# A change to a kernel

A Trainium2 kernel in Tile. Each change is traced through the code before it is run; then its result is given, and at the end why.

## The inputs

From the reference program:

~~~python
D_MODEL = 1024
BATCH = 1
SEQ = 512
DEPTH = 4
DEC_BATCH = 8
DEC_SEQ = 1
PAST_LEN = 512
PAGE_SIZE = 128
N_MIXERS = 3
N_A = (DEPTH + 2) // 3
N_B = (DEPTH + 1) // 3
N_C = DEPTH // 3
NSA_HEADS = 16
NSA_KV_HEADS = 4
NSA_GROUP = NSA_HEADS // NSA_KV_HEADS
HEAD_DIM = D_MODEL // NSA_HEADS
Q_WIDTH = NSA_HEADS * HEAD_DIM
KV_WIDTH = NSA_KV_HEADS * HEAD_DIM
NSA_IN = Q_WIDTH + 6 * KV_WIDTH + 3 * NSA_HEADS
CMP_LEN = 32
CMP_STRIDE = 16
SLC_BLOCK = 64
TOP_N = 16
WINDOW = 512
Q_BLOCK = 128
FORCE_BONUS = 1e3
ATTN_SCALE = HEAD_DIM ** -0.5
NEG_INF = -1e30
GMLP_WIDTH = D_MODEL
GMLP_GROUPS = 8
GMLP_GROUP_DIM = GMLP_WIDTH // GMLP_GROUPS
GMLP_CHUNK = 128
HGRN_EXPAND = 128
HGRN_HEADS = D_MODEL // HGRN_EXPAND
HGRN_DK = HGRN_EXPAND
HGRN_DV = D_MODEL // HGRN_HEADS
HGRN_WIDTH = HGRN_HEADS * HGRN_DK
HGRN_CHUNK = 64
FFN_HIDDEN = ((8 * D_MODEL + 3 * 256 - 1) // (3 * 256)) * 256
DEEPNORM_ALPHA = (2 * DEPTH) ** 0.25
DEEPNORM_BETA = (8 * DEPTH) ** -0.25
~~~

The reference program's inputs, by name, type and shape:

~~~text
x_prompt: float32 [1, 512, 1024]
x_sample: float32 [8, 1, 1024]
cache_cmp_kv: float32 [2, 40, 128, 2, 4, 64]
cache_slc_kv: float32 [2, 40, 128, 2, 4, 64]
cache_win_kv: float32 [2, 8, 512, 2, 4, 64]
state_hgrn: float32 [1, 8, 8, 128, 128]
page_table: int32 [8, 4]
ln_gain: float32 [4, 2, 1024]
ln_bias: float32 [4, 2, 1024]
ffn_w_in: float32 [4, 1024, 5632]
ffn_w_out: float32 [4, 2816, 1024]
nsa_w_in: float32 [2, 1024, 2608]
nsa_b_gate: float32 [2, 48]
nsa_w_cmp: float32 [2, 2, 32, 64, 64]
nsa_pe_cmp: float32 [2, 2, 32, 64]
nsa_w_out: float32 [2, 1024, 1024]
gmlp_w_in: float32 [1, 1024, 2048]
gmlp_b_in: float32 [1, 2048]
gmlp_ln_v: float32 [1, 2, 1024]
gmlp_w_sp: float32 [1, 8, 128, 128]
gmlp_b_sp: float32 [1, 8, 128]
gmlp_w_out: float32 [1, 1024, 1024]
hgrn_w_in: float32 [1, 1024, 4096]
hgrn_lb_logits: float32 [4, 1024]
hgrn_norm_gain: float32 [1, 128]
hgrn_w_out: float32 [1, 1024, 1024]
~~~

## The kernel

This version passes the check below. Parts that the changes do not touch are left out, as marked.

~~~python
from contextlib import ExitStack
import concourse.bass as bass
import concourse.tile as tile
from concourse import mybir
from concourse._compat import with_exitstack
FT = mybir.dt.float32
FR = mybir.dt.float32r
I32 = mybir.dt.int32
AF = mybir.ActivationFunctionType
OP = mybir.AluOpType
AX = mybir.AxisListType
DEPTH = 4
TP, TS = 512, 8
T = TP + TS
HS = ((0, 256), (256, 520))
ALPHA = (2 * DEPTH) ** 0.25
EPS = 1e-5
CH = (8, 7, 7)
NFF = sum(CH)
SLOTS = 38
LAG = 3
PVLAG = 2
DEFER = 0
AHEAD = 3
LN_EXP, SIGMOID, GELU, SILU = 6, 2, 10, 18
def chain(*gs):
    for g in gs:
        yield from g
def alternate(*gs):
    live = list(gs)
    while live:
        for x in list(live):
            try:
                next(x)
                yield
            except StopIteration:
                live.remove(x)
def wait(n):
    for _ in range(n):
        yield
def step(g, n):
    for _ in range(n):
        next(g, None)
def run(g):
    for _ in g:
        pass
class Weights:
    def __init__(self, net):
        self.net, self.nc = net, net.nc
        self.src, self.raw, self.hl = [], {}, {}
        self.nd = self.ncv = 0
        self.rawn, self.ahead = 3, 2
    def plan(self, aps):
        i0 = len(self.src)
        self.src += aps
        return list(range(i0, len(self.src)))
    def _dma(self):
        ap = self.src[self.nd]
        t = self.net.flat(FT)
        self.nc.sync.dma_start(t[:, :ap.shape[1]], ap)
        self.raw[self.nd] = t
        self.nd += 1
    def _conv(self):
        i = self.ncv
        while self.nd <= i:
            self._dma()
        n = self.src[i].shape[1]
        r = self.raw.pop(i)
        h, l = self.net.flat(FR), self.net.flat(FR)
        c = (n // 256) * 128
        for a, b in ((0, c), (c, n)):
            self.nc.scalar.copy(h[:, a:b], r[:, a:b])
            self.nc.vector.tensor_sub(l[:, a:b], r[:, a:b], h[:, a:b].bitcast(FT))
        self.hl[i] = (h, l)
        self.ncv += 1
    def need(self, i):
        lim = min(len(self.src), i + 1 + self.ahead)
        while self.ncv < lim:
            self._conv()
        while self.nd < min(len(self.src), self.ncv + self.rawn):
            self._dma()
        return self.hl[i]
    def done(self, i):
        del self.hl[i]
class Split:
    def __init__(self, net):
        self.net, self.h, self.l = net, {}, {}
        self.pend = {}
    def pair(self, j):
        if j not in self.h:
            self.h[j], self.l[j] = self.net.slot(FR), self.net.slot(FR)
        return self.h[j], self.l[j]
    def put(self, k, c0, c1, src):
        h, l = self.pair(k // 2)
        self.net.split(h[:, k % 2, c0:c1], l[:, k % 2, c0:c1], src)
    def put2(self, j, c0, c1, src):
        h, l = self.pair(j)
        self.net.split(h[:, :, c0:c1], l[:, :, c0:c1], src)
    def get(self, k, c0, c1):
        if c0 in self.pend:
            run(self.pend.pop(c0))
        return self.h[k // 2][:, k % 2, c0:c1], self.l[k // 2][:, k % 2, c0:c1]
class Net:
    def __init__(self, ctx, tc, a):
        self.tc, self.nc, self.a = tc, tc.nc, a
        self.cp = ctx.enter_context(tc.tile_pool(name="cp", bufs=1))
        self.gp = ctx.enter_context(tc.tile_pool(name="gp", bufs=SLOTS))
        self.sm = ctx.enter_context(tc.tile_pool(name="sm", bufs=2))
        self.pp = ctx.enter_context(tc.tile_pool(name="pp", bufs=8, space=bass.MemoryType.PSUM))
        self.W = Weights(self)
        self.x = self.cp.tile([128, 8, T], FT, name="x")
        self.X = Split(self)
        self.par = []
        self.tab = None
    def ps(self):
        return self.pp.tile([128, 512], FT, name="ps", tag="ps")
    def slot(self, dt=FT):
        return self.gp.tile([128, 2, 528], dt, name="g", tag="g")
    def flat(self, dt=FT):
        return self.slot(dt).rearrange("p a b -> p (a b)")
    def small(self, name, n, bufs=1, dt=FT):
        return self.sm.tile([128, n], dt, name=name, tag=name, bufs=bufs)
    def row(self):
        return self.sm.tile([128, 264], FT, name="row", tag="row", bufs=8)
    def setup(self):
        nc, a = self.nc, self.a
        for h in range(2):
            c0, c1 = HS[h]
            nc.scalar.dma_start(self.x[:, :, c0:c1], a["xT"][:, :, c0:c1])
        self.ones = self.cp.tile([128, 128], FT, name="ones")
        nc.gpsimd.memset(self.ones, 1.0 / 1024)
        self.ones8 = self.cp.tile([128, 128], FT, name="ones8")
        nc.gpsimd.memset(self.ones8, 1.0 / 128)
        self.eps = self.cp.tile([128, 1], FT, name="eps")
        nc.gpsimd.memset(self.eps, EPS)
        self.ident = self.cp.tile([128, 128], FT, name="ident")
        nc.scalar.dma_start(self.ident, a["ident"])
        gb = self.cp.tile([128, 9, 2, 8], FT, name="lngb")
        nc.scalar.dma_start(gb, a["ln_gb"])
        self.gb = gb
        self.gn = self.cp.tile([128, 9, 8], FT, name="lngn")
        nc.gpsimd.tensor_scalar(self.gn, gb[:, :, 0, :], -0.5, None, op0=OP.mult)
        for h in range(2):
            c0, c1 = HS[h]
            for j in range(4):
                self.X.put2(j, c0, c1, self.x[:, 2 * j:2 * j + 2, c0:c1])
    def split(self, h, l, src):
        self.nc.scalar.copy(h, src)
        self.nc.vector.tensor_sub(l, src, h.bitcast(FT))
    def spawn(self, g, rate=1.0):
        self.par.append([g, rate, 0.0])
        return g
    def tick(self):
        for x in list(self.par):
            x[2] += x[1]
            while x[2] >= 1:
                x[2] -= 1
                try:
                    next(x[0])
                except StopIteration:
                    self.par.remove(x)
                    break
    def drain(self):
        while self.par:
            self.tick()
    def mm(self, unit, nk, R, half):
        nc = self.nc
        H, L = self.W.need(unit)
        c0, c1 = HS[half]
        n = c1 - c0
        p = self.ps()
        for k in range(nk):
            s = slice(k * 128, k * 128 + 128)
            a, b = R.get(k, c0, c1)
            nc.tensor.matmul(p[:, :n], H[:, s], a, start=k == 0, stop=False)
            nc.tensor.matmul(p[:, :n], L[:, s], a, start=False, stop=False)
            nc.tensor.matmul(p[:, :n], H[:, s], b, start=False, stop=k == nk - 1)
            if k % 2:
                self.tick()
        return p
    @staticmethod
    def order(n, first, last):
        o = [(i, 0) for i in range(first)] + [(i, 1) for i in range(first)]
        for i in range(first, n - last):
            o += [(i, 0), (i, 1)]
        return o + [(i, 0) for i in range(n - last, n)] + [(i, 1) for i in range(n - last, n)]
    def ln(self, half, li, sums, pair, out):
        nc = self.nc
        c0, c1 = HS[half]
        n = c1 - c0
        yield
        pm = self.ps()
        nc.tensor.matmul(pm[:, :n], self.ones, sums[:, :n], start=True, stop=True)
        yield
        q, sq = [], []
        for j in range(4):
            xs = pair(j, c0, c1)
            if j % 2 == 0:
                sq.append(self.flat()[:, :4 * n].rearrange("p (b t) -> p b t", b=4))
            nc.vector.tensor_sub(xs, xs, pm[:, None, :n].to_broadcast([128, 2, n]))
            nc.scalar.activation(sq[-1][:, 2 * (j % 2):2 * (j % 2) + 2], xs, AF.Square)
            if j % 2:
                yield
        for j in range(2):
            q.append(self.row())
            nc.vector.tensor_reduce(q[-1][:, :n], sq[j].rearrange("p b t -> p t b"), op=OP.add, axis=AX.X)
            yield
        yield
        pv = self.ps()
        for i in range(2):
            nc.tensor.matmul(pv[:, :n], self.ones, q[i][:, :n], start=i == 0, stop=i == 1)
        y = self.row()[:, :n]
        yield
        self.guess([y], [pv[:, :n]])
        yield
        self.newton([y], [pv[:, :n]])
        for j in range(4):
            xs = pair(j, c0, c1)
            nc.vector.tensor_mul(xs, xs, y[:, None, :].to_broadcast([128, 2, n]))
            for k in (0, 1):
                kk = 2 * j + k
                nc.gpsimd.tensor_scalar(xs[:, k], xs[:, k], self.gn[:, li, kk:kk + 1],
                                        self.gb[:, li, 1, kk:kk + 1], op0=OP.mult, op1=OP.add)
# ... lines 224 to 226 left out
    def table(self, i):
        nc = self.nc
        if self.tab != i:
            self.tab = i
            nc.scalar.add_instruction(mybir.InstLoadActFuncSet(
                act_func_set_id=i, name=nc.get_next_instruction_name(), engine=mybir.EngineType.Activation))
    def guess(self, ys, vs):
        self.table(LN_EXP)
        for y, v in zip(ys, vs):
            self.nc.scalar.activation(y, v, AF.Ln, bias=self.eps[:, 0:1])
        for y in ys:
            self.nc.scalar.activation(y, y, AF.Exp, scale=-0.5)
    def newton(self, ys, vs):
        nc = self.nc
        ws = [self.row()[:, :y.shape[1]] for y in ys]
        for w, y, v in zip(ws, ys, vs):
            nc.vector.scalar_tensor_tensor(w, v, EPS, y, op0=OP.add, op1=OP.mult)
        for w, y in zip(ws, ys):
            nc.vector.tensor_mul(w, w, y)
        for w, y in zip(ws, ys):
            nc.vector.scalar_tensor_tensor(y, w, -3.0, y, op0=OP.add, op1=OP.mult)
    def xpair(self, j, c0, c1):
        return self.x[:, 2 * j:2 * j + 2, c0:c1]
    def add_sum(self, sums, m, blk, prev, n):
        s = sums[:, :n]
        if m == 1:
            self.nc.gpsimd.tensor_add(s, prev, blk)
        elif m > 1:
            (self.nc.vector if m == 7 else self.nc.gpsimd).tensor_add(s, s, blk)
    def out_proj(self, units, nk, R, scale, li, first=0, last=4, final=False):
        nc = self.nc
        X = Split(self)
# ... lines 259 to 278 left out
    def plan_ffn(self, layer):
        a = self.a
        u, j0 = [], 0
        for n in CH:
            u.append(self.W.plan([a["ffn_in"][layer, j, s].rearrange("p k c -> p (k c)")
                                  for j in range(j0, j0 + n) for s in range(2)]))
            u.append(self.W.plan([a["ffn_out"][layer, m, :, j0:j0 + n].rearrange("p k c -> p (k c)")
                                  for m in range(8)]))
            j0 += n
        return u
    def ffn(self, layer, u):
        nc = self.nc
        X = self.X
# ... lines 292 to 307 left out
    def plan_gmlp(self, layer):
        a = self.a
        f = lambda ap: ap.rearrange("p k c -> p (k c)")
        self.gm = {}
        return (self.W.plan([f(a["gmlp_in"][m]) for m in list(range(8, 16)) + list(range(8))]),
                self.W.plan([f(a["gmlp_out"][m]) for m in range(8)]))
    def gmlp(self, layer, plan):
        nc, a = self.nc, self.a
        u_in, u_out = plan
        X = self.X
# ... lines 318 to 327 left out
        V = [self.slot() for _ in range(4)]
        U = [self.slot() for _ in range(4)]
        O = Split(self)
        sums = [self.row() for h in range(2)]
        def vout(j, c0, c1, xs):
            if c1 == T:
                nc.sync.dma_start(a["gv"][:, 2 * j:2 * j + 2, :], xs[:, :, TP - c0:T - c0])
# ... lines 335 to 390 left out
    def plan_hgrn(self, layer):
        a = self.a
        f = lambda ap: ap.rearrange("p k c -> p (k c)")
        return (self.W.plan([f(a["hgrn_in"][8 * b + h]) for h in range(8) for b in (1, 3, 0, 2)]),
                self.W.plan([f(a["hgrn_out"][m]) for m in range(8)]))
    def hgrn(self, layer, plan):
        nc, a = self.nc, self.a
        u_in, u_out = plan
        X = self.X
# ... lines 400 to 422 left out
        m8 = self.sm.tile([8, 8], FT, name="m8", tag="m8", bufs=1)
# ... lines 424 to 431 left out
        O = Split(self)
        c4 = lambda ap: ap.rearrange("p (c t) -> p c t", c=4)
        sl = lambda c: slice(c * 128, c * 128 + 128)
        def sample(h, QK, FV, G, S0):
            yield from wait(4)
            pt = self.ps()
            nc.tensor.transpose(pt[:8, :128], QK[:, 1, 512:520], self.ident)
# ... lines 439 to 443 left out
            nc.vector.tensor_mul(vd[:8], m8[:, :, None].to_broadcast([8, 8, 128]),
                                 pt[:8, None, 128:256].to_broadcast([8, 8, 128]))
            yield from wait(3)
            for i in range(2):
                pp = self.ps()
# ... lines 449 to 458 left out
        def head(h, QK, FV, G, smp):
            f, v, sg, o = FV[:, 0], FV[:, 1], G[:, 0], G[:, 1]
            at = c4(attn[:, h % 2, :512])
            ZB = self.slot()
# ... lines 463 to 473 left out
                def halves(t, o0, s0):
                    ap = t[:, 0]
                    return bass.AP(tensor=ap.tensor, offset=ap.offset + o0,
                                   ap=[ap.ap[0], [s0, 2], [2 * w, n], [1, w]])
# ... lines 478 to 485 left out
            def level(i):
                p = P[i] = self.ps()
                qk = cur[i]
                for c in range(4):
                    nc.tensor.matmul(p[:, sl(c)], qk[:, 1, sl(c)], qk[:, 0, sl(c)], start=True, stop=True)
            def put(i):
                nc.vector.copy_predicated(at, mask[:, None, i, :].to_broadcast([128, 4, 128]), c4(P.pop(i)))
# ... lines 493 to 511 left out
            VK = self.slot()
            vt, kt = VK[:, 0], VK[:, 1]
            nc.scalar.copy(vt[:, :512], pv)
            nc.scalar.copy(kt[:, :512], pk)
            yield from wait(2)
            pz = self.ps()
            for c in range(4):
                nc.tensor.matmul(pz[:, sl(c)], kt[:, sl(c)], vt[:, sl(c)], start=True, stop=True)
            yield
            Z = c4(ZB[:, 0, :512])
# ... lines 522 to 525 left out
            nc.sync.dma_start(a["hp"][h], Z[:, 3])
            yield from wait(3)
            po = self.ps()
            for c in range(4):
# ... lines 530 to 536 left out
            for c0, c1 in HS:
                nc.scalar.activation(rows[c0][:, :c1 - c0], o[:, c0:c1], AF.Square)
            yield from wait(2)
            pm = {c0: self.ps() for c0, c1 in HS}
            for c0, c1 in HS:
# ... lines 542 to 557 left out
        for h in range(8):
            S0 = self.flat()[:, :1024].rearrange("p (b v) -> p b v", b=8)
            nc.gpsimd.dma_start(S0, a["hgrn_state"][:, h].rearrange("b k v -> k b v"))
            QK, FV, G = self.slot(), self.slot(), self.slot()
# ... lines 562 to 564 left out
                p = self.mm(u_in[4 * h + m], 8, X, hf)[:, :n]
                if m == 0:
                    f, k = FV[:, 0, c0:c1], QK[:, 1, c0:c1]
                    self.table(SIGMOID)
                    nc.scalar.activation(f, p, AF.Sigmoid)
                    nc.scalar.activation(k, p, AF.Sigmoid, scale=-1.0)
                    nc.vector.tensor_scalar(f, f, oml[:, h:h + 1], lb[:, h:h + 1], op0=OP.mult, op1=OP.add)
                    nc.vector.tensor_scalar(k, k, oml[:, h:h + 1], None, op0=OP.mult)
                elif m == 1:
                    self.table(SIGMOID)
                    nc.scalar.activation(G[:, 0, c0:c1], p, AF.Sigmoid)
                    nc.vector.tensor_mul(G[:, 0, c0:c1], G[:, 0, c0:c1], p)
                elif m == 2:
                    nc.scalar.copy(QK[:, 0, c0:c1], p)
                else:
                    nc.scalar.copy(FV[:, 1, c0:c1], p)
            if gen is not None:
                run(gen)
            smp = self.spawn(sample(h, QK, FV, G, S0))
            gen = self.spawn(head(h, QK, FV, G, smp))
        run(gen)
        self.out_proj(u_out, 8, O, ALPHA, 2 * layer)
    def plan_nsa(self, layer):
        a, j = self.a, layer // 3
        f = lambda ap: ap.rearrange("p k c -> p (k c)")
        return (self.W.plan([f(a["nsa_in"][j, m]) for m in range(21)]),
                self.W.plan([f(a["nsa_out"][j, m]) for m in range(8)]))
    def nsa(self, layer, plan):
        nc, a = self.nc, self.a
        u_in, u_out = plan
        lj = layer // 3
        X = self.X
        nphys = a["cache_cmp"].shape[1]
        self.W.rawn, self.W.ahead = 2, 1
        cst = self.small("ncst", 672)
        nc.scalar.dma_start(cst, a["nsa_cst"])
        tri = cst[:, :512]
        cmask = cst[:, 512:640].rearrange("p (q c) -> p q c", q=4)
        valid = cst[:, 640:641]
        m8, gm = cst[:, 641:649], cst[:, 649:653]
        brsel, hsel = cst[:48, 653:656], cst[:48, 656:672]
        ptt = self.sm.tile([1, 32], I32, name="ptt", tag="ptt", bufs=1)
        nc.scalar.dma_start(ptt, a["page_table"].rearrange("a b -> (a b)")[None, :])
        bgate = self.small("nbg", 1)
        nc.scalar.dma_start(bgate, a["nsa_bg"][lj])
        WC = [self.flat()[:, :1024].rearrange("p (l c) -> p l c", l=8) for _ in range(2)]
        for kv in range(2):
            nc.scalar.dma_start(WC[kv], a["nsa_wc"][lj, :, kv])
        kcS = self.sm.tile([128, 2, 2, 9, 32], FT, name="kcS", tag="kcS", bufs=1)
        nc.gpsimd.memset(kcS, 0.0)
        zero = self.flat()
        nc.gpsimd.memset(zero, 0.0)
        KV, PTC = self.flat(FR), self.slot(FR)
        nc.vector.tensor_copy(KV, zero)
        nc.vector.tensor_copy(PTC.rearrange("p a b -> p (a b)"), zero)
        KC = KV[:, :768].rearrange("p (g s c) -> p g s c", g=2, s=2)
        VC = KV[:, 768:1024].rearrange("p (g c) -> p g c", g=2)
        KN = self.sm.tile([128, 2, 2, 2, 8], FT, name="KN", tag="KN", bufs=1)
        Qd = self.sm.tile([128, 2, 8, 16], FT, name="Qd", tag="Qd", bufs=1)
        nc.gpsimd.memset(Qd, 0.0)
        gt = self.sm.tile([128, 4, 48], FT, name="gt", tag="gt", bufs=1)
        g3 = self.small("g3", 4)
        oT = [None] * 4
        c4 = lambda ap: ap.rearrange("p (c t) -> p c t", c=4)
        Q, K, V, F = {}, {}, {}, {}
        SG = self.slot()
        sg = SG[:, 0]
        def page(i, dst, src):
            v = nc.sync.value_load(ptt[0:1, i:i + 1], min_val=0, max_val=nphys - 1)
            nc.sync.dma_start(dst, src[bass.DynSlice(v, 1)])
        def gates():
            p = self.ps()
            for b in range(4):
                nc.tensor.transpose(p[:, b * 128:b * 128 + 128], sg[:, b * 128:b * 128 + 128], self.ident)
            M = SG[:48, 1, :128].rearrange("p (b h) -> p b h", b=8)
            nc.vector.tensor_mul(M, sg[:48, 512:520, None].to_broadcast([48, 8, 16]),
                                 hsel[:, None, :].to_broadcast([48, 8, 16]))
            yield
            p2 = self.ps()
            nc.tensor.matmul(p2[:, :3], M.rearrange("p b h -> p (b h)"), brsel, start=True, stop=True)
            nc.vector.tensor_copy(gt, c4(p)[:, :, :48])
            nc.vector.tensor_copy(g3[:, :3], p2[:, :3])
            yield
        def compress(g):
            src = a["cache_cmp"][lj].rearrange("n p g c -> n g p c")[:, g]
            A = self.flat()[:64, :592].rearrange("p (v n) -> p v n", v=2)
            B = self.flat()[:64, :592].rearrange("p (v n) -> p v n", v=2)
            for c0, c1 in ((0, 18), (18, 37)):
                cm = self.sm.tile([128, 19, 128], FT, name="cm", tag="cm", bufs=1)
                for i in range(c0, min(c1, 32)):
                    page(i, cm[:, i - c0, :], src)
                    if i % 4 == 3:
                        yield
                cv = cm.rearrange("p n (v l j) -> p n v l j", v=2, l=8)
                if c1 == 37:
                    nc.sync.dma_start(cm[:, 18, :], a["nsa_pe"][lj])
                    while (g, 0) not in F:
                        yield
                    kf = F.pop((g, 0))
                    for kv in range(2):
                        sv = kf[kv * 64:kv * 64 + 64, 0, :512].rearrange("p (n j l m) -> p n l j m", n=4, j=8, l=8)
                        for m in range(2):
                            for n in range(4):
                                eng = nc.scalar.copy if m else nc.vector.tensor_copy
                                eng(cv[m * 64:m * 64 + 64, 14 + n, kv], sv[:, n, :, :, m])
                        yield
                n = (c1 - c0) * 8
                for kv in range(2):
                    p = self.ps()
                    for l in range(8):
                        nc.tensor.matmul(p[:, :n], WC[kv][:, l], cv[:, :c1 - c0, kv, l, :], start=l == 0, stop=l == 7)
                    nc.scalar.copy(A[:, kv, c0 * 8:c1 * 8], p[:64, :n])
                    nc.scalar.copy(B[:, kv, c0 * 8:c1 * 8], p[64:, :n])
                    yield
            r = g % 2 * 64
            pet = self.small("pet", 2)[:64]
            w = lambda ap: ap.rearrange("p (b c) -> p b c", c=32)[:, :, :31]
            for kv in range(2):
                nc.vector.tensor_add(pet[:, kv:kv + 1], A[:, kv, 288:289], B[:, kv, 289:290])
                nc.vector.scalar_tensor_tensor(kcS[r:r + 64, kv, g // 2, :, :31], w(A[:, kv, :288]), pet[:, kv:kv + 1],
                                               w(B[:, kv, 1:289]), op0=OP.add, op1=OP.add)
            yield
            kc = kcS[r:r + 64, 0, g // 2, 8, :31]
            H, L = KC[:, g % 2, 0, :31], KC[:, g % 2, 1, :31]
            o = 64 - r
            nc.scalar.copy(H[r:r + 64], kc)
            nc.scalar.copy(H[o:o + 64], kc)
            nc.vector.tensor_sub(L[r:r + 64], kc, H[r:r + 64].bitcast(FT))
            nc.vector.tensor_sub(L[o:o + 64], kc, H[r:r + 64].bitcast(FT))
            p = self.ps()
            nc.tensor.transpose(p[:32, :128], kcS[:, 1, g // 2, 8, :], self.ident)
            vc = VC[:32, g % 2]
            nc.scalar.copy(vc[:, :64], p[:32, r:r + 64])
            nc.vector.tensor_sub(vc[:, 64:], p[:32, r:r + 64], vc[:, :64].bitcast(FT))
            yield
        def values(g):
            V[g] = self.slot(FR)
            for br in (1, 2):
                p = self.ps()
                kf = F.pop((g, br))
                for b in range(4):
                    nc.tensor.transpose(p[:, b * 128:b * 128 + 128], kf[:, b * 128:b * 128 + 128], self.ident)
                v = c4(V[g][:, br - 1, :512])
                nc.scalar.copy(v[:, :, :64], c4(p)[:, :, 64:])
                nc.vector.tensor_sub(v[:, :, 64:], c4(p)[:, :, 64:], v[:, :, :64].bitcast(FT))
                yield
        def attend(g):
            oT[g] = self.slot()
            D, pv, due = {}, [], []
            def defer(f):
                due.append([DEFER, f])
            def flush():
                for x in list(due):
                    if x[0] == 0:
                        x[1]()
                        due.remove(x)
                    x[0] -= 1
            def scores_cmp(qb):
                q0 = qb * 128
                p = self.ps()
                for i in range(4):
                    q = Q[g, i // 2][:, i % 2, q0:q0 + 128]
                    for s in range(2):
                        nc.tensor.matmul(p[:, 32 * i:32 * i + 192], q, KC[:, g % 2, s], start=s == 0, stop=s == 1)
                yield
                P = self.slot()
                z = P[:, 0, :128].rearrange("p (i c) -> p i c", i=4)
                t = P[:, 1, :8]
                nc.vector.tensor_add(z, p[:, :128].rearrange("p (i c) -> p i c", i=4),
                                     cmask[:, None, qb, :].to_broadcast([128, 4, 32]))
                nc.vector.tensor_reduce(t[:, :4], z, op=OP.min, axis=AX.X)
                nc.vector.tensor_sub(z, z, t[:, :4, None].to_broadcast([128, 4, 32]))
                self.table(LN_EXP)
                nc.scalar.activation(z, z, AF.Exp, scale=-1.0)
                yield
                nc.vector.tensor_reduce(t[:, 4:8], z, op=OP.add, axis=AX.X)
                nc.vector.reciprocal(t[:, 4:8], t[:, 4:8])
                nc.vector.tensor_mul(t[:, 4:8], t[:, 4:8], gt[:, qb, 4 * g:4 * g + 4])
                if qb == 0:
                    nc.vector.tensor_scalar(t[:, 4:8], t[:, 4:8], valid, None, op0=OP.mult)
                nc.vector.tensor_mul(z, z, t[:, 4:8, None].to_broadcast([128, 4, 32]))
                D[qb, 0] = z
                yield
            def scores(qb, br):
                q0, n = qb * 128, qb * 128 + 128
                nn = max(n, 256)
                kt = K[g, br]
                Ps = [self.slot(), self.slot()]
                st = self.small("nst", 8, bufs=4)
                for i in range(4):
                    p = self.ps()
                    q = Q[g, i // 2][:, i % 2, q0:n]
                    for s in range(2):
                        nc.tensor.matmul(p[:, :nn], q, kt[:, s, :nn], start=s == 0, stop=s == 1)
                    P = Ps[i // 2][:, i % 2, :n]
                    nc.vector.tensor_tensor_reduce(P, p[:, :n], tri[:, 512 - n:], 1.0, 3e38, OP.add, OP.min,
                                                   st[:, i:i + 1])
                    defer(lambda P=P, i=i: (self.table(LN_EXP), nc.scalar.activation(
                        P, P, AF.Exp, bias=st[:, i:i + 1], scale=-1.0, accum_out=st[:, 4 + i:5 + i])))
                    yield
                yield
                nc.vector.reciprocal(st[:, 4:8], st[:, 4:8])
                nc.vector.tensor_mul(st[:, 4:8], st[:, 4:8], gt[:, qb, 16 * br + 4 * g:16 * br + 4 * g + 4])
                for i in range(4):
                    P = Ps[i // 2][:, i % 2, :n]
                    nc.vector.tensor_scalar(P, P, st[:, 4 + i:5 + i], None, op0=OP.mult)
                D[qb, br] = Ps
                yield
            def mix(qb, br):
                Ps = D.pop((qb, br))
                if br == 0:
                    p = self.ps()
                    for i in range(4):
                        nc.tensor.transpose(p[:32, i * 128:i * 128 + 128], Ps[:, i], self.ident)
                    self.split(PTC[:32, 0, :512], PTC[:32, 1, :512], p[:32])
                    pv.append((VC[:, g % 2], PTC, True, False, qb))
                    yield from products(PVLAG)
                    return
                for kb in range(qb + 1):
                    p = self.ps()
                    for i in range(4):
                        nc.tensor.transpose(p[:, i * 128:i * 128 + 128],
                                            Ps[i // 2][:, i % 2, kb * 128:kb * 128 + 128], self.ident)
                    PT = self.slot(FR)
                    nc.scalar.copy(PT[:, 0, :512], p)
                    defer(lambda p=p, PT=PT: nc.vector.tensor_sub(PT[:, 1, :512], p, PT[:, 0, :512].bitcast(FT)))
                    pv.append((V[g][:, br - 1, kb * 128:kb * 128 + 128], PT, False, br == 2 and kb == qb, qb))
                    yield from products(PVLAG)
            def products(lag):
                while len(pv) > lag:
                    v, PT, start, stop, qb = pv.pop(0)
                    if start:
                        D["o"] = self.ps()
                    o = D["o"]
                    for s in range(2):
                        nc.tensor.matmul(o, v, PT[:, s, :512], start=start and s == 0, stop=stop and s == 1)
                    if stop:
                        yield
                        t = self.flat()[:64, :512]
                        nc.scalar.copy(t, o[64:])
                        w = lambda ap, e: ap.rearrange("p (i e t) -> p i e t", i=2, e=2)[:, :, e]
                        for e in range(2):
                            nc.vector.tensor_add(oT[g][64 * e:64 * e + 64, :, qb * 128:qb * 128 + 128],
                                                 w(o[:64], e), w(t, e))
                yield
            units = [(qb, br) for qb in range(4) for br in range(3)]
            late = []
            for qb, br in units:
                late.append(mix(qb, br))
                cur = scores(qb, br) if br else scores_cmp(qb)
                for _ in alternate(cur, *([late.pop(0)] if len(late) > LAG else [])):
                    flush()
                    yield
            for m in late + [products(0)]:
                for _ in m:
                    flush()
                    yield
        def sample():
            Qp = self.slot()[:, 0, :512].rearrange("p (v b c) -> p v b c", v=2, b=8)
            nc.gpsimd.memset(Qp, 0.0)
            for i in range(2):
                nc.vector.tensor_copy(Qp[:, :, i::2, 16 * i:16 * i + 16], Qd[:, :, i::2, :])
            O = self.ps()
            first = [True]
            def acc(out, l, r, stop=False):
                nc.tensor.matmul(out, l, r, start=first[0], stop=stop)
                first[0] = False
            def soft(P, n, br):
                st = self.small("sst", 4, bufs=2)
                nc.vector.tensor_reduce(st[:, 0:1], P[:, :n], op=OP.min, axis=AX.X)
                self.table(LN_EXP)
                nc.scalar.activation(P[:, :n], P[:, :n], AF.Exp, bias=st[:, 0:1], scale=-1.0, accum_out=st[:, 1:2])
                nc.vector.reciprocal(st[:, 1:2], st[:, 1:2])
                nc.vector.tensor_mul(st[:, 1:2], st[:, 1:2], g3[:, br:br + 1])
                nc.vector.tensor_scalar(P[:, :n], P[:, :n], st[:, 1:2], None, op0=OP.mult)
            def rows(br, v):
                ts = []
                for b in range(8 + AHEAD):
                    if b < 8:
                        t = self.flat()[:, :1024].rearrange("p (n c) -> p n c", n=4)
                        if br == 1:
                            for n in range(4):
                                page(4 * b + n, t[:, n, :], a["cache_slc"][lj, v])
                        else:
                            nc.sync.dma_start(t, a["cache_win"][lj, v, b])
                        ts.append(t)
                    if b >= AHEAD:
                        yield b - AHEAD, ts.pop(0)
            def begin(br):
                S = self.ps()
                for b, t in rows(br, 0):
                    kb = t.rearrange("p n (v c) -> p n v c", v=2)
                    r = b // 2 * 32
                    for v in range(2):
                        nc.tensor.matmul(S[r:r + 32], Qp[:, v, b], kb[:, :, v], start=b % 2 == 0 and v == 0,
                                         stop=b % 2 == 1 and v == 1)
                        yield
                Sn = self.ps()
                for v in range(2):
                    nc.tensor.matmul(Sn[:, :8], Qd[:, v].rearrange("p b h -> p (b h)"), KN[:, br - 1, 0, v],
                                     start=v == 0, stop=v == 1)
                for v in range(2):
                    nc.tensor.transpose(Sn[:8, 128 + 128 * v:256 + 128 * v], KN[:, br - 1, 1, v], self.ident)
                PP = self.slot()
                P, w = PP[:, 0], PP[:, 1]
                nc.scalar.copy(P[:, :512], S)
                if br == 2:
                    nc.vector.memset(P[:, 0:1], 1e30)
                nc.vector.tensor_mul(w[:, :8], Sn[:, :8], m8)
                nc.vector.tensor_reduce(P[:, 512:513], w[:, :8], op=OP.add, axis=AX.X)
                nc.vector.tensor_copy(w[:8, 16:272], Sn[:8, 128:384])
                soft(P, 513, br)
                nc.vector.tensor_scalar(w[:, :8], m8, P[:, 512:513], None, op0=OP.mult)
                D[br] = P, w
                yield
            def end(br):
                P, w = D.pop(br)
                values = rows(br, 1)
                PT = self.flat()[:, :1024].rearrange("p (n b c) -> p n b c", n=4, b=8)
                nc.gpsimd.memset(PT, 0.0)
                p = self.ps()
                for n in range(4):
                    nc.tensor.transpose(p[:, n * 128:n * 128 + 128], P[:, n * 128:n * 128 + 128], self.ident)
                p2 = self.ps()
                nc.tensor.transpose(p2[:8, :128], w[:, :8], self.ident)
                pv = p.rearrange("p (m i h) -> p m i h", i=2, h=16)
                dv = PT.rearrange("p n (m i) c -> p (n m) i c", i=2)
                for i in range(2):
                    nc.vector.tensor_copy(dv[:, :, i, 16 * i:16 * i + 16], pv[:, :, i])
                nc.scalar.copy(w[:8, 272:400], p2[:8, :128])
                yield
                acc(O[:, :256], w[:8, 272:400], w[:8, 16:272])
                for b, vb in values:
                    r = b // 2 * 32
                    for n in range(4):
                        acc(O[r:r + 32, :256], PT[:, n, b], vb[:, n])
                        yield
            def comp():
                S = self.ps()
                for v in range(2):
                    nc.tensor.matmul(S[:, :256], Qd[:, v].rearrange("p b h -> p (b h)"), kcS[:, 0, v, :8],
                                     start=v == 0, stop=v == 1)
                p = self.ps()
                for n in range(2):
                    for v in range(2):
                        nc.tensor.transpose(p[:, n * 256 + v * 128:n * 256 + v * 128 + 128],
                                            kcS[:, 1, v, 4 * n:4 * n + 4], self.ident)
                PP, VT = self.slot(), self.slot()
                b8 = lambda ap: ap.rearrange("p (b c) -> p b c", b=8)
                e, P = b8(PP[:, 0, :256]), PP[:, 1, :32]
                m = m8[:, :, None].to_broadcast([128, 8, 32])
                nc.scalar.copy(VT[:, 0, :512], p)
                nc.vector.tensor_mul(e, b8(S[:, :256]), m)
                nc.vector.tensor_reduce(P, e.rearrange("p b c -> p c b"), op=OP.add, axis=AX.X)
                yield
                soft(P, 31, 0)
                nc.vector.memset(P[:, 31:32], 0.0)
                nc.vector.tensor_mul(e, P[:, None, :].to_broadcast([128, 8, 32]), m)
                yield
                p = self.ps()
                for n in range(2):
                    nc.tensor.transpose(p[:, n * 128:n * 128 + 128], PP[:, 0, n * 128:n * 128 + 128], self.ident)
                nc.scalar.copy(VT[:, 1, :256], p[:, :256])
                yield
                D[0] = VT
            def comp_end():
                VT = D.pop(0)
                for n in range(2):
                    acc(O[:, :256], VT[:, 1, n * 128:n * 128 + 128], VT[:, 0, n * 256:n * 256 + 256], stop=n == 1)
                yield
            D = {}
            yield from begin(1)
            yield from comp()
            yield from begin(2)
            yield from end(1)
            yield from end(2)
            yield from comp_end()
            e = self.flat()
            z = e[:, :256].rearrange("p (g d) -> p g d", g=4)
            nc.vector.tensor_mul(z, O[:, :256].rearrange("p (g d) -> p g d", g=4),
                                 gm[:, :, None].to_broadcast([128, 4, 64]))
            nc.vector.tensor_reduce(e[:, 256:320], z.rearrange("p g d -> p d g"), op=OP.add, axis=AX.X)
            p = self.ps()
            nc.tensor.transpose(p[:64, :128], e[:, 256:320], self.ident)
            pv = p[:64, :128].rearrange("p (b g i e) -> p g i e b", b=8, g=4, i=2)
            for g in range(4):
                for j in range(2):
                    nc.vector.tensor_copy(oT[g][64 * j:64 * j + 64, :, 512:520], pv[:, g, :, j])
            yield
        def evac(m, h, p):
            c0, c1 = HS[h]
            n = c1 - c0
            pn = min(c1, TP) - c0
            if m == 0:
                self.table(SIGMOID)
                nc.scalar.activation(sg[:, c0:c1], p[:, :n], AF.Sigmoid, bias=bgate[:, 0:1])
                if h == 1:
                    self.spawn(gates())
                return
            g, u = divmod(m - 1, 5)
            r = g % 2 * 64
            if u < 3:
                if h == 0:
                    T_[u] = self.slot() if u < 2 else T_[1]
                    if u:
                        K[g, u] = self.slot(FR)
                kf = T_[u][:, u // 2]
                nc.scalar.copy(kf[:, c0:c1], p[:, :n])
                if h == 1:
                    nc.scalar.dma_start(a["kv"][lj, u * 4 + g], kf[:, :520])
                if u:
                    H, L = K[g, u][:, 0], K[g, u][:, 1]
                    s = slice(c0, c0 + pn)
                    nc.scalar.copy(H[:64, s], p[:64, :pn])
                    nc.vector.tensor_copy(H[64:, s], p[:64, :pn])
                    nc.vector.tensor_sub(L[:64, s], kf[:64, s], H[:64, s].bitcast(FT))
                    nc.vector.tensor_sub(L[64:, s], kf[:64, s], H[:64, s].bitcast(FT))
                    if h == 1:
                        for kv in range(2):
                            nc.vector.tensor_copy(KN[r:r + 64, u - 1, kv, g // 2], kf[64 * kv:64 * kv + 64, 512:520])
                        F[g, u] = kf
                elif h == 1:
                    F[g, 0] = T_[0]
            else:
                i = u - 3
                if h == 0:
                    Q[g, i] = self.slot(FR)
                q = Q[g, i]
                for e in range(2):
                    s, o = slice(64 * e, 64 * e + 64), slice(64 - 64 * e, 128 - 64 * e)
                    qh = q[s, e, c0:c0 + pn]
                    nc.scalar.activation(qh, p[s, :pn], AF.Copy, scale=-0.125)
                    nc.vector.scalar_tensor_tensor(q[o, e, c0:c0 + pn], p[s, :pn], -0.125, qh.bitcast(FT),
                                                   op0=OP.mult, op1=OP.subtract)
                    if h == 1:
                        nc.vector.tensor_scalar(Qd[r:r + 64, g // 2, :, 4 * g + 2 * i + e], p[s, TP - c0:T - c0], -0.125,
                                                None, op0=OP.mult)
        T_ = {}
        att = cmp = None
        for m, h in self.order(21, 4, 0):
            if m and (m - 1) % 5 == 0 and h == 0:
                cmp = self.spawn(compress((m - 1) // 5), 0.6)
            p = self.mm(u_in[m], 8, X, h)
            evac(m, h, p)
            if m and m % 5 == 0 and h == 1:
                g = m // 5 - 1
                for x in (cmp, att):
                    if x is not None:
                        run(x)
                if g < 3:
                    att = self.spawn(chain(values(g), attend(g)), 2.5)
        att, smp = chain(values(3), attend(3)), sample()
        for _ in att:
            step(smp, 1)
        O = Split(self)
        def put(half):
            c0, c1 = HS[half]
            for g in range(4):
                O.put2(g, c0, c1, oT[g][:, :, c0:c1])
            yield
# ... lines 1025 to 1028 left out
PHASES = [("nsa", 0), ("ffn", 0), ("gmlp", 1), ("ffn", 1), ("hgrn", 2), ("ffn", 2), ("nsa", 3), ("ffn", 3)]
@with_exitstack
def body(ctx, tc, a, phases=PHASES):
    net = Net(ctx, tc, a)
    ctx.enter_context(tc.manual_schedule())
    plans = [getattr(net, "plan_" + ph[0])(ph[1]) for ph in phases]
    net.setup()
    for ph, pl in zip(phases, plans):
        getattr(net, ph[0])(ph[1], pl)
    net.drain()
    tc.nc.sync.dma_start(a["yT"], net.x)
def constants(np):
    p = np.arange(128)
    s, t = p[:, None], p[None]
    big = lambda m: np.where(m, 1e30, 0.0)
    levels = [s == t] + [(s // (2 * w) == t // (2 * w)) & (s % (2 * w) < w) & (t % (2 * w) >= w)
                         for w in (1, 2, 4, 8, 16, 32, 64)]
    c, q = np.arange(32)[None, None], np.arange(4)[None, :, None]
    cmp_mask = big((c == 31) | (16 * c + 31 > q * 128 + p[:, None, None])).reshape(128, 128)
    cst = [np.zeros((128, 384)), big(t > s), cmp_mask, s >= 31, s // 16 == np.arange(8)[None],
           s % 16 // 4 == np.arange(4)[None], s // 16 == np.arange(3)[None], s % 16 == np.arange(16)[None]]
    return {"ident": np.eye(128, dtype=np.float32), "hmask": np.stack(levels, 1).astype(np.float32),
            "nsa_cst": np.concatenate([x.astype(np.float32) for x in cst], 1)}
# ... lines 1052 to 1089 left out
    def key_value(c):
        k, v = c[..., 0, :, :], c[..., 1, :, :]
        sh, nd = k.shape[:-3], len(k.shape) - 3
        k = k.reshape(sh + (128, 2, 2, 64)).transpose(tuple(range(nd)) + (nd + 2, nd + 3, nd + 1, nd))
        return np.stack([k.reshape(sh + (128, 256)), v.reshape(sh + (128, 256))], 1)
# ... lines 1095 to 1098 left out
OUTS = {"yT": (128, 8, T), "kv": (2, 12, 128, T), "gv": (128, 8, TS), "hp": (8, 128, 128), "hs": (TS, 8, 128, 128)}
def results(r):
    y = r["yT"].transpose(2, 1, 0).reshape(T, 1024)
    kv = r["kv"].reshape(2, 3, 4, 2, 64, T).transpose(1, 0, 5, 3, 2, 4)
    pages = [x[:, :TP].reshape(2, 4, 128, 2, 4, 64) for x in kv[:2]]
    new = [x[:, TP:].reshape(2, TS, 1, 2, 4, 64) for x in kv]
    out = (y[:TP].reshape(1, TP, 1024), y[TP:].reshape(TS, 1, 1024), pages[0], new[0], pages[1], new[1],
           kv[2][:, :TP].reshape(2, 1, TP, 2, 4, 64), new[2],
           r["gv"].transpose(2, 1, 0).reshape(1, TS, 1, 1024), r["hp"].reshape(1, 1, 8, 128, 128),
           r["hs"].reshape(1, TS, 8, 128, 128))
    return out
def kernel(**inputs):
    import numpy as np
    import concourse.bacc as bacc
    from concourse.bass_utils import run_bass_kernel_spmd
    nc = bacc.Bacc("TRN2", target_bir_lowering=False, num_devices=1)
    arrays, args = arrange(np, inputs), {}
    for name, x in arrays.items():
        args[name] = nc.dram_tensor(name, x.shape, mybir.dt.from_np(x.dtype), kind="ExternalInput").ap()
    for name, shape in OUTS.items():
        args[name] = nc.dram_tensor(name, shape, FT, kind="ExternalOutput").ap()
# ... lines 1120 to 1124 left out
~~~

## The check

Each version is built for the chip and then run in the instruction-level simulator with its race detector on. The run must end, and the outputs must be finite and agree with the reference within bounds. A version can fail by a data race, a semaphore race, a deadlock, NaN or inf, wrong values, a read of memory that it has not written, or a refusal by the build. The simulator fills memory that was never written with NaN and refuses most reads of bytes that still belong to an earlier tile. Tile gives a tile its slot at its first write; tiles of one tag take their slots in the order in which the code first writes them, while other ready work may be reordered; a deadlock over slots is found when the kernel is built.

## Change 1, to the kernel above

~~~diff
--- before.py
+++ after.py
@@ -20,7 +20,7 @@
 SLOTS = 38
 LAG = 3
 PVLAG = 2
-DEFER = 0
+DEFER = 2
 AHEAD = 3
 LN_EXP, SIGMOID, GELU, SILU = 6, 2, 10, 18
 def chain(*gs):
~~~

### Trace

1. The diff has one hunk: the module constant `DEFER` goes from 0 to 2. It is read only in `due.append([DEFER, f])` inside `attend`. Two kinds of deferred work pass there: the Exp ACTIVATE in `scores` (in place on `P`, a `g` tile; bias `st[:, i:i+1]`; sum into `st[:, 4+i:5+i]`, tag `nst`, bufs 4), and the `tensor_sub` in `mix` (reads `p`, tag `ps`; writes `PT[:, 1, :512]`, tag `g`). No shape, pool or bank changes.

2. How many flushes does an entry now wait? `flush` tests `x[0] == 0` first and then does `x[0] -= 1`. With DEFER 0, the first flush after the append runs it. With DEFER 2, flush 1 takes 2 to 1, flush 2 takes 1 to 0, and flush 3 runs it. The delay is in code emission: the instruction is traced later, so its dependencies are built from the later place.

3. How many flushes lie between an append and its consumer in `scores`? The driver is `for _ in alternate(cur, ...): flush(); yield`, one flush per generator step. A mix joins only if `len(late) > LAG`, with LAG 3. Units go (0,0), (0,1), (0,2), (1,0), so `late` has 1, 2, 3 entries in the first three units. `cur` therefore runs alone there.

4. Unit (0,1), g = 0, q0 = 0, n = 128, nn = 256, by hand:
 - Step i=0 appends e0, flush: e0 = 1.
 - Step i=1 appends e1, flush: e0 = 0, e1 = 1.
 - Step i=2 appends e2, flush: e0 runs and writes `st[:, 4]`.
 - Step i=3 appends e3, flush: e1 runs, `st[:, 5]` written; e3 = 1.
 - The bare `yield`, flush: e2 runs, `st[:, 6]` written; e3 = 0.
 - The next step emits `nc.vector.reciprocal(st[:, 4:8], st[:, 4:8])`, before any third flush for e3.

5. Does anything else write `st[:, 7]` before that? `tensor_tensor_reduce` writes only `st[:, i:i+1]`, columns 0 to 3, and no memset touches `st`. Column 7's sole earlier producer was e3's `accum_out`. This is the first `nst` tile the kernel uses, since g = 0 comes first and (0,0) goes through `scores_cmp`, which takes no `nst`. So the reciprocal reads column 7 of a fresh tile that holds nothing from this kernel. Tile cannot add a wait on an instruction emitted later; it would see only a read and then a write.

6. What follows in the same step? `tensor_mul` and then `tensor_scalar(P, P, st[:, 7:8])` for i=3 scale the raw, not exponentiated scores by that value, `D[0, 1]` is set, and only the flush after this emits e3, applying Exp on the spoiled `P`. So even a finite column 7 would leave wrong weights for head 3.

7. Does a joined mix supply the missing flush? In (1,1) the joined mix is mix(0,1), with one `kb`. It gives about one yield from `products` and ends early, while `cur` has four score steps and the bare yield. By i=3 `cur` is alone again, so the same miss recurs. Longer mixes at higher qb can give the third flush, but (0,1) comes long before them.

8. Second kind: `PT[:, 1]`. The entry is pushed with `pv.append` and consumed when `len(pv) > PVLAG`, two pushes later. In the tail, `for m in late + [products(0)]`, a mix runs alone: push, flush, push, flush, push and matmul. Only two flushes precede the matmul on `PT[:, 1, :512]`, whereas three are needed. PT comes from the recycled `g` tag of 38 slots, so the low half may still hold an earlier tile's bytes. This is the same sort of fault, later in time.

9. Do longer lives of `p` exhaust slots? A `ps` tile in `mix` is held for two more steps. A few further `ps()` calls fall in that span, against 8 buffers, with `D["o"]` holding one. The span does not reach 8 from the printed code, so no cycle is shown. The closures also bind `P`, `i`, `p` and `PT` by default argument, and `st` belongs to its own `scores` call, so no name goes astray.

10. Weighing: step 4 is certain on every schedule, because emission order itself puts the read before its writer. A slot deadlock is not supported. The forecast is a read of never-written bytes in `st[:, 7:8]` at the first `scores` unit; the NaN fill there could also be reported as NaN, which is the near alternative. Wrong values rank behind both.

Verdict before the run: it reads memory that it has not written, or goes out of bounds (chance of passing: 2 in 100).

### Result

The version read memory that it had not written, or went out of bounds.

~~~text
RuntimeError: Attempt to read data for sbuf tensor nst_1066 (id: 80) accessed memory that's partially uninitialized
~~~

## Trying a fix

Steps 4 and 5 found it: `nst_1066` is the `st` tile, and its unwritten column 7 is read by `reciprocal` before e3 is emitted. Step 8's `PT[:, 1]` is the same slip. Each consumer must force its own entry; extra yields would shift slot lifetimes.

~~~diff
--- before.py
+++ after.py
@@ -714,4 +714,8 @@
             def defer(f):
                 due.append([DEFER, f])
+                return due[-1]
+            def settle(x):
+                while x in due:
+                    due.pop(0)[1]()
             def flush():
                 for x in list(due):
@@ -760,8 +764,9 @@
                     nc.vector.tensor_tensor_reduce(P, p[:, :n], tri[:, 512 - n:], 1.0, 3e38, OP.add, OP.min,
                                                    st[:, i:i + 1])
-                    defer(lambda P=P, i=i: (self.table(LN_EXP), nc.scalar.activation(
+                    last = defer(lambda P=P, i=i: (self.table(LN_EXP), nc.scalar.activation(
                         P, P, AF.Exp, bias=st[:, i:i + 1], scale=-1.0, accum_out=st[:, 4 + i:5 + i])))
                     yield
                 yield
+                settle(last)
                 nc.vector.reciprocal(st[:, 4:8], st[:, 4:8])
                 nc.vector.tensor_mul(st[:, 4:8], st[:, 4:8], gt[:, qb, 16 * br + 4 * g:16 * br + 4 * g + 4])
@@ -778,5 +783,5 @@
                         nc.tensor.transpose(p[:32, i * 128:i * 128 + 128], Ps[:, i], self.ident)
                     self.split(PTC[:32, 0, :512], PTC[:32, 1, :512], p[:32])
-                    pv.append((VC[:, g % 2], PTC, True, False, qb))
+                    pv.append((VC[:, g % 2], PTC, True, False, qb, None))
                     yield from products(PVLAG)
                     return
@@ -788,10 +793,11 @@
                     PT = self.slot(FR)
                     nc.scalar.copy(PT[:, 0, :512], p)
-                    defer(lambda p=p, PT=PT: nc.vector.tensor_sub(PT[:, 1, :512], p, PT[:, 0, :512].bitcast(FT)))
-                    pv.append((V[g][:, br - 1, kb * 128:kb * 128 + 128], PT, False, br == 2 and kb == qb, qb))
+                    x = defer(lambda p=p, PT=PT: nc.vector.tensor_sub(PT[:, 1, :512], p, PT[:, 0, :512].bitcast(FT)))
+                    pv.append((V[g][:, br - 1, kb * 128:kb * 128 + 128], PT, False, br == 2 and kb == qb, qb, x))
                     yield from products(PVLAG)
             def products(lag):
                 while len(pv) > lag:
-                    v, PT, start, stop, qb = pv.pop(0)
+                    v, PT, start, stop, qb, x = pv.pop(0)
+                    settle(x)
                     if start:
                         D["o"] = self.ps()
~~~

`settle` empties the queue from its front through the named entry, so all four Exps precede `reciprocal` and each `tensor_sub` precedes its matmul, also under `products(0)`. `DEFER` stays 2 and no generator gains a step. The remaining risk is PSUM: a lone mix can keep three `p` tiles pending, beside `D["o"]` and about three from `sample` or `mm`. That makes seven of eight buffers, close but likely enough. Chance of passing: 86 in 100.

The patched version passed the check.

The run confirms the patched version in the simulator (no chip run). The patch cures the fault: `settle` emits each writer before its reader. "Each consumer must force its own entry" is too strong: enough further yields also put the writer first. Given up is part of the delay: the fourth Exp runs after two flushes when `cur` is alone, and `due.pop(0)` takes earlier entries along. The `mix` and `products` hunks were not tested alone.

## Why change 1 failed

The deciding rule is Tile's dependency tracking, which goes by the accesses already emitted: a reader emitted before its writer gets no dependency on it. With `DEFER = 0` the flush after step i=3 emitted the fourth Exp, ahead of the bare `yield` and the `reciprocal`.

A chip would give wrong values too (not run): head 3's raw scores would be scaled by a value not derived from the sum of their exponentials, and Exp applied afterwards.

The trace in hindsight. The forecast was right. Step 4 decided it, with step 5 showing that nothing else writes column 7 before the `reciprocal`. Recounted: three flushes needed, two available in `scores` while `cur` is alone; in the tail of `mix` two before a third push where no `stop` adds a step, and only one for the last `PT` before `products(0)`.
The result settles that the checker reports the read itself, not a later NaN. Step 8's second fault was never reached; the patched version closes it by settling each entry before its matmul. Step 9's slot count was only estimated; the failing run shows that the build ended, so no slot deadlock stopped it, and the patched version built as well.

To carry over. When a change delays the emission of deferred instructions, count the flushes between each append and its first consumer, in the unit where other generators add the fewest. An instruction emitted after its reader gives that reader nothing to wait for.
